# A change to a kernel

A Trainium2 kernel in raw Bass. Each change is traced through the code before it is run; then its result is given, and at the end why.

## The inputs

From the reference program:

~~~python
D_MODEL = 1024
BATCH = 1
SEQ = 256
DEPTH = 2
HEAD_DIM = 64
FOX_HEADS = 4
SB_HEADS = 4
MLA_HEADS = 4
MLA_Q_RANK = 256
MLA_KV_RANK = 128
MLA_NOPE_DIM = 64
MLA_ROPE_DIM = 32
MLA_V_DIM = 128
ROPE_THETA = 10000.0
BLOCK_Q = 128
FOX_W = FOX_HEADS * HEAD_DIM
SB_W = SB_HEADS * HEAD_DIM
MLA_W = MLA_HEADS * MLA_V_DIM
MIX_W = FOX_W + SB_W + MLA_W
IN_SPLITS = (FOX_W, FOX_W, FOX_W, FOX_HEADS, SB_W, SB_W, SB_W, MLA_Q_RANK, MLA_KV_RANK, MLA_ROPE_DIM)
IN_W = sum(IN_SPLITS)
PEER_HEADS = 8
PEER_NKEYS = 128
PEER_EXPERTS = PEER_NKEYS * PEER_NKEYS
PEER_QDIM = 128
PEER_TOPK = 16
TOKEN_CHUNK = 128
PLE_DIM = 256
EPS = 1e-6
kernel_name = "hymba_fox_stickbreak_mla_peer_trunk"
_drawn_inputs = setup_inputs
def setup_inputs(seed: int = 0) -> dict:
    key = jax.random.key(seed)
    ks = jax.random.split(key, 24)
    f32 = jnp.float32
    def normal(k, shape, scale):
        return jax.random.normal(k, shape, f32) * scale
    def gain(k, shape):
        return 1.0 + 0.02 * jax.random.normal(k, shape, f32)
    return {
        "x": normal(ks[0], (BATCH, SEQ, D_MODEL), 1.0),
        "p": normal(ks[1], (DEPTH, BATCH, SEQ, PLE_DIM), 1.0),
        "positions": jnp.broadcast_to(jnp.arange(SEQ, dtype=jnp.int32), (BATCH, SEQ)),
        "norm_mix_g": gain(ks[2], (DEPTH, D_MODEL)),
        "w_in": normal(ks[3], (DEPTH, D_MODEL, IN_W), D_MODEL ** -0.5),
        "b_forget": jax.random.uniform(ks[4], (DEPTH, FOX_HEADS), f32, 1.0, 5.0),
        "mla_q_norm_g": gain(ks[5], (DEPTH, MLA_Q_RANK)),
        "w_uq": normal(ks[6], (DEPTH, MLA_Q_RANK, MLA_HEADS * (MLA_NOPE_DIM + MLA_ROPE_DIM)), MLA_Q_RANK ** -0.5),
        "mla_kv_norm_g": gain(ks[7], (DEPTH, MLA_KV_RANK)),
        "w_ukv": normal(ks[8], (DEPTH, MLA_KV_RANK, MLA_HEADS * (MLA_NOPE_DIM + MLA_V_DIM)), MLA_KV_RANK ** -0.5),
        "mix_out_norm_g": gain(ks[9], (DEPTH, MIX_W)),
        "w_o": normal(ks[10], (DEPTH, MIX_W, D_MODEL), MIX_W ** -0.5),
        "norm_ffn_g": gain(ks[11], (DEPTH, D_MODEL)),
        "peer_w_query": normal(ks[12], (DEPTH, D_MODEL, PEER_HEADS * PEER_QDIM), D_MODEL ** -0.5),
        "peer_sub_keys": normal(ks[13], (DEPTH, PEER_HEADS, 2, PEER_NKEYS, PEER_QDIM // 2), (PEER_QDIM // 2) ** -0.5),
        "peer_u": normal(ks[14], (DEPTH, PEER_EXPERTS, D_MODEL), D_MODEL ** -0.5),
        "peer_v": normal(ks[15], (DEPTH, PEER_EXPERTS, D_MODEL), PEER_HEADS ** -0.5),
        "w_ple": normal(ks[16], (DEPTH, PLE_DIM, D_MODEL), PLE_DIM ** -0.5),
        "ple_norm_g": gain(ks[17], (DEPTH, D_MODEL)),
        "w_ple_gate": normal(ks[18], (DEPTH, D_MODEL, D_MODEL), D_MODEL ** -0.5),
        "final_norm_g": gain(ks[19], (D_MODEL,)),
    }
def setup_inputs(seed=0):
    import zlib
    import numpy as np
    out = dict(_drawn_inputs(seed))
    spreads = {}
    factors = {'mla_q_norm_g': 2.987, 'ple_norm_g': 24.427, 'final_norm_g': 8.086}
    for name, (base, spread) in spreads.items():
        noise = np.random.default_rng([zlib.crc32(name.encode()), seed]).standard_normal(out[name].shape)
        drawn = base * np.exp(spread * noise) if base else spread * noise
        out[name] = __import__('jax').numpy.asarray(drawn.astype(out[name].dtype))
    for name, factor in factors.items():
        out[name] = (out[name] * factor).astype(out[name].dtype)
    return out
~~~

## The kernel

This version passes the check below. Parts that the changes do not touch are left out, as marked.

~~~python
from contextlib import ExitStack
import numpy as np
import concourse.bass as bass
from concourse import mybir
ALU = mybir.AluOpType
ACT = mybir.ActivationFunctionType
AX_X = mybir.AxisListType.X
F32 = mybir.dt.float32
I32 = mybir.dt.int32
U32 = mybir.dt.uint32
P = 128
D = 1024
KT = D // P
SEQ, TILES, DEPTH = 256, 2, 2
STEPS = DEPTH * TILES
HEADS, HD = 4, 64
NOPE, ROPE, VD = 64, 32, 128
QK = NOPE + ROPE
QR, KVR = 256, 128
# ... lines 20 to 26 left out
WRING, WSLOT = 3, 2048
# ... lines 28 to 39 left out
C_ID, C_LE, C_GT, C_STRICT, C_LATER, C_BLOCK, C_FREQ, C_IOTA, C_ONE = 0, 128, 256, 384, 512, 640, 704, 720, 736
C_W = 737
HALF_P, HALF_D = P // 2, D // 2
TILES_PE = [(0, 0), (1, 1), (1, 0), (0, 1)]
G_MIX, G_Q, G_KV, G_OUT, G_PLE, G_FFN, G_W = 0, 8, 10, 11, 19, 27, 35
# ... lines 45 to 132 left out
        turn = Shares(stream, w)
# ... lines 134 to 158 left out
def trunk(nc, x, p_t, pos, gains, forget_b, ffn_g, final_g, w_in, w_latent, w_out, w_query, keys,
          rows, w_ple, w_gate, consts, out):
    with ExitStack() as ctx:
        def sb(name, shape, dt=F32):
            return ctx.enter_context(nc.sbuf_tensor(name, shape, dt))
        def sem(name):
            return ctx.enter_context(nc.semaphore(name))
        ring = sb("ring", [P, RING, 2 * D])
        wring = sb("wring", [P, WRING, WSLOT])
        h = sb("h", [P, TILES, D])
        hT = sb("hT", [P, KT, P])
        y = sb("y", [P, D])
        xc = sb("xc", [P, 2, D])
        wa = sb("wa", [P, 2048])
        wb = sb("wb", [P, 2048])
        cst = sb("cst", [P, C_W])
        gn = sb("gn", [P, DEPTH, G_W])
        fb = sb("fb", [P, DEPTH, HEADS])
# ... lines 177 to 179 left out
        lifts = sb("lifts", [P, TILES, D])
# ... lines 181 to 198 left out
        inv = sb("inv", [P, 4, 3])
        top_v = sb("top_v", [P, 2 * PH, TOPK])
        top_i = sb("top_i", [P, 2 * PH, TOPK], U32)
        best_v = sb("best_v", [P, PH, TOPK])
        gsum = sb("gsum", [P, 2, PH])
# ... lines 204 to 209 stand in the diff
        diag = sb("diag", [P, RING, HALF_P])
        acc = ctx.enter_context(nc.psum_tensor("acc", [P, 2, 512], F32))
        bank = [ctx.enter_context(nc.psum_tensor(f"bank{i}", [P, 512], F32)) for i in range(6)]
        ident = cst[:, C_ID:C_ID + P]
        tri_le = cst[:, C_LE:C_LE + P]
        tri_gt = cst[:, C_GT:C_GT + P]
        ones = cst[:, C_ONE:C_ONE + 1].broadcast_to([P, P])
        strict = cst[:, C_STRICT:C_STRICT + P]
        not_later = cst[:, C_LATER:C_LATER + P]
        iota = cst[:, C_IOTA:C_IOTA + TOPK]
        block_id = cst[:, C_BLOCK:C_BLOCK + HALF_P]
# ... lines 221 to 223 left out
        logb = wb[:, 0:1024].rearrange("p (t c) -> p t c", t=2)
        lom = wb[:, 1024:2048].rearrange("p (t c) -> p t c", t=2)
        mla_s = wb[:, 1024:2048].rearrange("p (h k) -> p h k", h=HEADS)
        gate_s = wb[:, 0:1024]
        qTs = wb[:, 256:768].rearrange("p (g two c) -> p g two c", g=2, two=2)
        qTf = wb[:].rearrange("p (g x) -> p g x", g=2)[:, :, 768:1024].rearrange("p g (two c) -> p g two c", two=2)
        query_room = wb[:, 256:1024], wb[:, 1792:2048]
        gain_blocks = wa[:, 0:1024].rearrange("p (k c) -> p k c", k=KT)
        final_gain = held[:, 2, 0:D]
        lat = wa[:, 512:512 + QR + KVR]
        latT = wa[:, 0:3 * P].rearrange("p (k c) -> p k c", k=3)
        rot = wb[:, 0:(HEADS + 1) * ROPE].rearrange("p (h c) -> p h c", h=HEADS + 1)
        rot_p = wa[:, 1024:1024 + 4 * (HEADS + 1) * HALF].rearrange("p (i h c) -> p i h c", i=4, h=HEADS + 1)
# ... lines 237 to 242 stand in the diff
        part_f, part_id = (y[:, i * 256:(i + 1) * 256].rearrange("p (h two k) -> p h two k", two=2, h=PH) for i in range(2))
        part_i = part_f.bitcast(U32)
        best_f, spare_f = (y[:, 256 + i * 128:256 + (i + 1) * 128].rearrange("p (h k) -> p h k", h=PH) for i in range(2))
        best_i = best_f.bitcast(U32)
        pT = tuple(lifts[:, 1, i * 512:(i + 1) * 512].rearrange("p (a s) -> p a s", a=2) for i in range(DEPTH))
        kTf = (kTf0[:], lifts[:, 0, 0:256].rearrange("p (g c) -> p g c", g=2))
        kTs = (kTs0[:], lifts[:, 0, 256:512].rearrange("p (g c) -> p g c", g=2))
# ... lines 250 to 258 left out
        sig_tail = wb[:, 0:1024].rearrange("p (r n) -> p r n", r=2)
        turned_tail = ((bank[0][:, 0:256], bank[0][:, 256:512]), (bank[1][:, 0:256], acc[:, 0, 0:256]))
        gate_parts = (bank[3], acc[:, 1, :])
# ... lines 262 to 276 left out
        def score(hp, s):
            hd, half = divmod(hp, 2)
            b, col = divmod(hd, 4)
            if s == 0:
# ... lines 281 to 287 stand in the diff
        held_keys_in = sem("held_keys_in")
        first_gain_in = sem("first_gain_in")
        final_gain_in = sem("final_gain_in")
        gain_blocks_ready = sem("gain_blocks_ready")
# ... lines 292 to 312 left out
        zeroed = sem("zeroed")
        angles_ready = sem("angles_ready")
        trig_ready = sem("trig_ready")
        normed = sem("normed")
# ... lines 317 to 320 left out
        cum_copied = sem("cum_copied")
        slab_in = [sem(f"slab_in{k}") for k in range(KT)]
        slab_used = sem("slab_used")
        latent_r = sem("latent_r")
        ple_r = sem("ple_r")
        heads_ready = sem("heads_ready")
        forget_in = sem("forget_in")
        forget_ln = sem("forget_ln")
        latents_left = sem("latents_left")
        logf_ready = sem("logf_ready")
        cum_ready = sem("cum_ready")
        latent_turned = sem("latent_turned")
# ... lines 333 to 389 left out
        def front_banks(s):
            return [acc[:, 0, :], acc[:, 1, :], bank[4][:, :], bank[5][:, :]] if s == 1 else [b[:, :] for b in bank[2:6]]
        def waiter(eng):
            seen = {}
            def next_of(s, n=1):
                seen[s.name] = seen.get(s.name, 0) + n
                eng.wait_ge(s, seen[s.name])
            return next_of
        @block.sync
        def _(sp):
# ... lines 400 to 408 stand in the diff
                load(ring[:, k, 0:IN_W], w_in[0, k * P:(k + 1) * P, :], slab_in[k])
                if k == 1:
                    load(h[:, 1, :], x[P:2 * P, :], x_in[1])
# ... lines 412 to 422 left out
            def load_out(l):
                for k in range(OUT_HELD, KT // 2):
                    load(slab(KT // 2 + k - OUT_HELD), source["out"](l, k), held_in[KT // 2 + k - OUT_HELD])
            def load_p(l):
                load(pT[l], p_t[l * 2 * P:(l + 1) * 2 * P, :].rearrange("(a p) s -> p a s", p=P), pT_in[l])
            for n, (kind, k, s) in enumerate(order):
# ... lines 429 to 431 left out
                if n == 0:
                    load(held_latent[:], source["latent"](0, 0), held_latent_in)
                if n == WRING:
                    for i in range(KT // 2):
                        load(slab(i), source["query"](0, i), held_in[i])
                    load(held_keys[:], source["keys"](0, 0), held_keys_in)
# ... lines 438 to 440 left out
                if (kind, k, s) == ("in", 6, TILES):
                    sp.wait_ge(latent_done, TILES)
                    load(held_latent[:], source["latent"](1, 0), held_latent_in)
                if (kind, k, s) == ("in", 4, TILES):
                    load_out(1)
                if (kind, k, s) == ("out", 0, TILES):
                    for i in range(KT // 2):
                        load(slab(i), source["query"](1, i), held_in[i])
                    load(held_keys[:], source["keys"](1, 0), held_keys_in)
                if (kind, k, s) == ("gate", 2, STEPS - 2):
                    sp.wait_ge(query_ready, len(CHUNKS[0]) + 2 * (STEPS - 1))
                    load_p(1)
                    load(slab(0), source["ple"](l, 0), held_in[0])
                    load(slab(1), source["gate"](l, KEPT), held_in[1])
                src = source[kind](l, k)
                if len(src.shape) == 3:
                    dst = wring[:, n % WRING, :].rearrange("p (a n) -> p a n", a=2)
                else:
                    dst = wring[:, n % WRING, 0:src.shape[1]]
                sp.dma_start(dst, src).then_inc(weight_in[n % WRING], 16)
                if n == WRING - 1:
                    load_out(0)
                    load(xc[:, 0, :], ffn_g[0].partition_broadcast(P), first_gain_in)
            sp.wait_ge(ids_ready, chunks_until(STEPS - 1))
            sp.wait_ge(row_used, (STEPS - 1) * PAIRS + 1)
            load(final_gain, final_g.partition_broadcast(P), final_gain_in)
            for c in range(2):
                load(gain_tail[rows_of(c), :], final_g[cols_of(c)].partition_broadcast(HALF_P), gain_tail_in)
# ... lines 469 to 476 left out
        def _(pool):
# ... lines 478 to 495 left out
        def _(pe):
# ... lines 497 to 505 left out
            def experts(step, k):
# ... lines 507 to 509 left out
                if step == STEPS - 1 and k >= WHOLE:
                    r = (k - WHOLE) // TAIL
                    for c in range(2):
                        last = pe.matmul(acc[rows_of(c), r, :], diag[:, j, :], ring[:, j, D:][:, cols_of(c)],
# ... lines 514 to 516 left out
                for r, c in TILES_PE:
                    last = pe.matmul(acc[rows_of(c), r, :], diag[rows_of(r), j, :], ring[rows_of(r), j, D:][:, cols_of(c)],
                                     start=False, stop=True, skip_group_check=True)
                last.then_inc(row_used, 1)
            def begin(w):
# ... lines 522 to 524 left out
                else:
                    next_of(heads_ready, 6)
                for r, c in TILES_PE:
                    pe.matmul(acc[rows_of(c), r, :], block_id[rows_of(r), :], h[rows_of(r), w % 2, cols_of(c)],
                              start=True, stop=True, skip_group_check=True)
            def turn_half(src, half):
                for k in range(half * KT // 2, (half + 1) * KT // 2):
                    last = pe.transpose(bank[half][:, k % 4 * P:k % 4 * P + P], src[:, k * P:(k + 1) * P], ident)
                last.then_inc(turned, 1)
            def turn_rows(src):
                for half in range(2):
                    turn_half(src, half)
            def project(s, part, k, w, hT_s):
                b = front_banks(s)
# ... lines 539 to 550 left out
            def head_scores(s, qT, kT, width, fox):
                l, t = layer_tile(s)
                for kt in range(t + 1):
                    for hd in range(HEADS):
                        o = bank[kt][:, hd * P:(hd + 1) * P]
                        keys_at = slice(kt * P, (kt + 1) * P)
                        if fox:
                            pe.matmul(o, qT[:, hd // 2, hd % 2, :], kT[kt][:, hd // 2, :], start=True, stop=False)
                            last = pe.matmul(o, ident[:, hd:hd + 1].broadcast_to([P, P]), FT[:, keys_at],
                                             start=False, stop=True)
                        else:
                            last = pe.matmul(o, qT[0:width, hd, :], kT[kt][0:width, hd, :], start=True, stop=True)
                last.then_inc(scored, 1)
            def turn_probs(s, src):
                l, t = layer_tile(s)
                next_of(probs_ready, HEADS)
                for kt in range(t + 1):
                    for hd in range(HEADS):
                        last = pe.transpose(bank[2 + kt][:, hd * P:(hd + 1) * P], src[:, hd, kt * P:(kt + 1) * P], ident)
                last.then_inc(probs_turned, 1)
            def weigh(s, dst, src, v, width):
                l, t = layer_tile(s)
                for hd in range(HEADS):
                    for kt in range(t + 1):
                        last = pe.matmul(dst[:, hd * width:(hd + 1) * width], src[:, kt, hd * P:(hd + 1) * P],
                                         v(kt, hd), start=(kt == 0), stop=(kt == t))
                last.then_inc(attended, 1)
# ... lines 578 to 588 stand in the diff
                        next_of(hT_ready)
                    if s == 0:
                        pe.wait_ge(slab_in[k], 16)
                        w = ring[:, k, :]
# ... lines 593 to 598 left out
                    elif k == KT - 1:
                        last.then_inc(projected, 1)
                    turn()
            ahead_turn = [0]
# ... lines 603 to 608 stand in the diff
            def columns(first, end):
                if first == 0:
                    next_of(hT_ready, 2)
                for k in range(first, end):
# ... lines 613 to 615 left out
            def sums(s):
# ... lines 617 to 620 left out
                if t:
                    pe.matmul(cum[:, 0:HEADS], ones, logf[:, 0, :], start=False, stop=True)
                last = pe.matmul(cum[0:HEADS, P:2 * P], logf[:, t, :], tri_le, start=True, stop=(t == 0))
                if t:
                    last = pe.matmul(cum[0:HEADS, P:2 * P], logf[:, 0, :], ones, start=False, stop=True)
                last.then_inc(cum_ready, 1)
            def leave(s, turn):
# ... lines 628 to 632 left out
                next_of(normed)
                for k in range(3):
                    last = pe.transpose(turned_lat[:, k * P:(k + 1) * P], lat[:, k * P:(k + 1) * P], ident)
# ... lines 636 to 642 left out
            def turn_group(g):
                next_of(group_in)
                for k in (2 * g, 2 * g + 1):
                    last = pe.transpose(bank[5][:, k * P:(k + 1) * P], y[:, k * P:(k + 1) * P], ident)
                last.then_inc(group_turned, 1)
            def project_out(s, k, between=None):
# ... lines 649 to 655 left out
                for c in range(2):
                    for a in range(2):
                        last = pe.matmul(out_banks(s)[g][0][c][:, :], hT[:, 2 * k + a, :],
                                         w[:, a * D + c * 512:a * D + c * 512 + 512],
# ... lines 660 to 668 left out
            def turn_rest():
                next_of(normed)
                for k in range(KT // 2, KT):
                    last = pe.transpose(bank[2][:, k % 4 * P:k % 4 * P + P], y[:, k * P:(k + 1) * P], ident)
                last.then_inc(turned, 1)
            def query_group(g, first=0, end=KT // 2):
                heads = range(*CHUNKS[0][g])
                for k in range(first, end):
# ... lines 677 to 680 left out
                    for a in range(2):
                        for i, hd in enumerate(heads):
                            last = pe.matmul(query_place(g)[:, i * P:(i + 1) * P],
                                             held[:, k, :][:, a * D + hd * P:a * D + (hd + 1) * P], hT[:, 2 * k + a, :],
# ... lines 685 to 698 left out
            def rest(s, turn):
                l, t = layer_tile(s)
                if s == 1:
                    next_of(heads_ready, 2)
                    pe.wait_ge(scores_read, len(CHUNKS[0]))
                else:
# ... lines 705 to 711 stand in the diff
                for k in range(2):
# ... lines 713 to 718 stand in the diff
                last.then_inc(latent_done, 1)
                turn()
                if s == 0:
                    next_of(cum_copied)
                head_scores(s, qTf, kTf, HD, True)
# ... lines 724 to 726 left out
                for b, src in ((4, qf), (5, kf)):
                    for hd in range(HEADS):
                        last = pe.transpose(bank[b][0:QK, hd * P:(hd + 1) * P], src[:, hd, :], ident)
# ... lines 730 to 734 left out
                for kt in range(t + 1):
                    for pair in range(HEADS // 2):
                        last = pe.matmul(bank[kt][:, pair * 2 * P:(pair + 1) * 2 * P], kTs[kt][:, pair, :],
                                         qTs[:, pair, :, :], start=True, stop=True)
# ... lines 739 to 748 left out
                weigh(s, bank[4], probsT, lambda kt, hd: vf[kt][:, hd * HD:(hd + 1) * HD], HD)
                next_of(lom_ready)
                for kt in range(t + 1):
                    last = pe.matmul(bank[2 + kt][:, :], tri_gt, lom[:, kt, :], start=True, stop=(kt == t))
                    for later in range(kt + 1, t + 1):
                        last = pe.matmul(bank[2 + kt][:, :], ones, lom[:, later, :], start=False, stop=(later == t))
# ... lines 755 to 764 left out
                weigh(s, bank[4][:, 256:512], soft, lambda kt, hd: vs[kt][:, hd * HD:(hd + 1) * HD], HD)
# ... lines 766 to 782 left out
                if s > 0:
                    next_of(normed)
                    turn_rows(y)
# ... lines 786 to 793 left out
                if s > 0:
                    next_of(gain_blocks_ready)
                    next_of(gain_room)
                    for c in range(2):
                        last = pe.matmul(bank[2 + c][:, :], ones, wa[:, c * 512:(c + 1) * 512], start=True, stop=True)
# ... lines 799 to 924 left out
            def tail(row):
# ... lines 926 to 962 left out
                for at, dst in zip((0, TAIL_COLS), gate_parts):
                    gates(1, 0, KT, dst, TAIL_COLS, at)
# ... lines 965 to 969 left out
        def _(act):
            next_of = waiter(act)
            def experts(step, k):
# ... lines 973 to 981 left out
                act.activation(act_w[:, j:j + 1], g, ACT.Copy,
                               scale=gel[:, j:j + 1]).then_inc(weighted, 1)
                act.wait_ge(weighted, n + 1)
                act.activation(diag[:, j, :], block_id, ACT.Copy, scale=act_w[:, j:j + 1]).then_inc(diag_ready, 1)
# ... lines 986 to 990 left out
            def exps(s, src, slot, scale):
                l, t = layer_tile(s)
                next_of(peak_ready)
                for hd in range(HEADS):
                    act.activation(src[:, hd, 0:(t + 1) * P], src[:, hd, 0:(t + 1) * P], ACT.Exp,
                                   bias=peak[:, slot, hd:hd + 1], scale=scale,
                                   accum_out=den[:, slot, hd:hd + 1]).then_inc(probs_ready, 1)
            def copy_probsT(s):
                l, t = layer_tile(s)
                next_of(probs_turned)
                for kt in range(t + 1):
                    act.activation(probsT[:, kt, :], bank[2 + kt][:, :], ACT.Copy).then_inc(probsT_ready, 1)
            def copy_heads(s, groups=2):
                l, t = layer_tile(s)
                here = slice(t * P, (t + 1) * P)
                for b, qT, kT in list(zip(front_banks(s), (qTf, qTs), (kTf, kTs)))[0:groups]:
                    q2 = b[:, 0:256].rearrange("p (g c) -> p g c", g=2)
                    for half in range(2):
                        r = slice(half * HD, (half + 1) * HD)
                        act.activation(qT[r, :, half, :], q2[r, :, :], ACT.Copy).then_inc(heads_ready, 1)
                    act.activation(kT[t], b[:, 256:512].rearrange("p (g c) -> p g c", g=2),
                                   ACT.Copy).then_inc(heads_ready, 1)
            ahead_turn = [0]
            def ahead():
                n = ahead_turn[0]
                ahead_turn[0] += 1
                if n == 1:
# ... lines 1018 to 1020 left out
                    act.activation(table_spare[:], ident[:, 0:1], ACT.Exp).then_inc(act_done, 1)
# ... lines 1022 to 1027 left out
            def leave(s, turn):
                l, t = layer_tile(s)
                if s == 0:
                    act.wait_ge(zeroed, 3)
# ... lines 1032 to 1036 left out
                if s > 1:
                    wait_products(act, "in", s)
                next_of(forget_in)
                act.activation(zf[:, 2, :], zf[:, 1, :], ACT.Exp, scale=-1.0).then_inc(act_done, 1)
# ... lines 1041 to 1053 stand in the diff
                turn()
            def rest(s, turn):
                l, t = layer_tile(s)
                here = slice(t * P, (t + 1) * P)
# ... lines 1058 to 1062 left out
                r = inv[:, 1, 1:2]
                for c in range(2):
                    kv = bank[3 + c][:, 0:384].rearrange("p (h c) -> p h c", h=2)
                    act.activation(kf[:, 2 * c:2 * c + 2, 0:NOPE], kv[:, :, 0:NOPE], ACT.Copy, scale=r).then_inc(latent_copied, 1)
                    act.activation(vm[t][:, 2 * c:2 * c + 2, :], kv[:, :, NOPE:NOPE + VD], ACT.Copy,
                                   scale=r).then_inc(latent_copied, 1)
                if s == 0:
                    q3 = bank[2][:, 0:384].rearrange("p (h c) -> p h c", h=HEADS)
                    next_of(rot_left)
                    act.activation(qf[:, :, 0:NOPE], q3[:, :, 0:NOPE], ACT.Copy, scale=inv[:, 1, 0:1]).then_inc(latent_copied, 1)
# ... lines 1073 to 1076 left out
                for kt in range(t + 1):
                    act.activation(lom[:, kt, :], bank[kt][:, :], ACT.Abs, scale=FOX_SCALE).then_inc(act_done, 1)
                next_of(act_done, t + 1)
                for kt in range(t + 1):
                    act.activation(lom[:, kt, :], lom[:, kt, :], ACT.Exp, scale=-1.0).then_inc(act_done, 1)
# ... lines 1082 to 1086 left out
                act.activation(qTm[0:QK, :, :], bank[4][0:QK, :].rearrange("p (h c) -> p h c", h=HEADS),
                               ACT.Copy).then_inc(full_ready, 1)
                act.activation(kTm[t][0:QK, :, :], bank[5][0:QK, :].rearrange("p (h c) -> p h c", h=HEADS),
                               ACT.Copy).then_inc(full_ready, 1)
# ... lines 1091 to 1103 left out
                for _ in (HOPS + REST)[11:-1]:
# ... lines 1105 to 1107 left out
                for c in range(2) if s else ():
                    next_of(query_half)
                    act.activation(queryT[:, 4 * c:4 * c + 4, :], bank[2 + c][:, :].rearrange("p (h c) -> p h c", h=4),
                                   ACT.Copy).then_inc(query_ready, 1)
                turn()
            def copy_query(g):
# ... lines 1114 to 1117 left out
                act.activation(queryT[:, query_slot(a, 0):query_slot(a, 0) + z - a, :],
                               query_place(g).rearrange("p (h c) -> p h c", h=z - a), ACT.Copy).then_inc(query_ready, 1)
            def choose(s, c, turn):
# ... lines 1121 to 1125 left out
                for _ in CHOOSE[4:]:
                    turn()
                if s == 1 and c < 2:
# ... lines 1129 to 1132 left out
                    for half in range(2):
                        act.activation(lifts[:, c, half * 512:(half + 1) * 512], bank[2 + half][:, :],
                                       ACT.Copy).then_inc(lift_copied, 1)
            def gate_exps(s, c):
                next_of(gate_in)
                hs = gate_heads(s, c)
                if hs:
                    if (s, c) == (0, 0):
                        next_of(scale_ready)
                    act.activation(best_v[:, hs], best_v[:, hs], ACT.Exp,
                                   scale=ffn_r[:, s % 2:s % 2 + 1]).then_inc(gate_exp, 1)
# ... lines 1144 to 1146 left out
            def begin(w):
                if w == 0:
                    act.activation(table_spare[:], ident[:, 0:1], ACT.Gelu).then_inc(act_done, 1)
# ... lines 1150 to 1154 left out
                    act.wait_ge(zeroed, 5)
# ... lines 1156 to 1158 left out
                for c in range(2):
                    act.activation(h[rows_of(1), (w - 1) % 2, cols_of(c)], acc[rows_of(c), 1, :],
                                   ACT.Copy).then_inc(acc_read_act, 1)
            def embed(s, turn):
                for _ in embed_turns(s):
                    turn()
                act.activation(table_spare[:], ident[:, 0:1], ACT.Sigmoid).then_inc(act_done, 1)
                next_of(act_done)
                next_of(ple_r)
                for c in range(2):
# ... lines 1169 to 1172 left out
                    act.activation(gate_s[:, c * 512:(c + 1) * 512], bank[2 + c][:, :], ACT.Sigmoid,
                                   scale=inv[:, 1, 0:1]).then_inc(sig_ready, 1)
            def lift(s):
                if s == STEPS - 1:
                    for r in range(2):
                        act.activation(xc_tail[1][rows_of(r), :], xc[rows_of(1), 1, :], ACT.Copy).then_inc(xc_tail_ready, 1)
            def tail(row):
                for i in range(TAIL):
                    row(i)
                act.activation(table_spare[:], ident[:, 0:1], ACT.Sigmoid).then_inc(act_done, 1)
# ... lines 1183 to 1185 left out
                act.activation(sig_tail[:, 0, :], bank[2][:, :], ACT.Sigmoid, scale=ffn_r[:, 0:1]).then_inc(tail_sig, 1)
                for i, part in enumerate(gate_parts):
                    act.wait_ge(tail_gated, 2 + i)
                    act.activation(sig_tail[:, 1, i * TAIL_COLS:(i + 1) * TAIL_COLS], part[:, 0:TAIL_COLS], ACT.Sigmoid,
                                   scale=ffn_r[:, 1:2]).then_inc(tail_sig, 1)
                act.wait_ge(tail_scaled, 1)
                act.activation(result_tail[:, 0, :], sig_tail[:, 0, :], ACT.Copy, scale=inv[:, 1, 0:1]).then_inc(act_done, 1)
# ... lines 1193 to 1198 left out
        def _(dve):
            next_of = waiter(dve)
            def link(ins):
                ins.then_inc(dve_done, 1)
                next_of(dve_done)
            def experts(step, k):
# ... lines 1205 to 1213 left out
                dve.tensor_tensor_reduce(out=u, in0=u, in1=x, scale=1.0, scalar=0.0,
                                         op0=ALU.mult, op1=ALU.add, accum_out=pre[:, j:j + 1]).then_inc(dotted, 1)
            def rsqrt(n, done=dve_done, half=ssq, at=0):
                v = half[:, at:at + n]
                g, a, b = (inv[:, i, at:at + n] for i in range(1, 4))
                link(dve.tensor_scalar(g.bitcast(U32), v.bitcast(U32), 1, None, ALU.logical_shift_right))
                link(dve.tensor_scalar(g.bitcast(I32), g.bitcast(I32), -1.0, float(0x5ef759df - 2 ** 31), ALU.mult, ALU.add))
                for i in range(3):
                    if n == 1 and half is ssq:
                        link(dve.tensor_scalar(b, g, g, v, ALU.mult, ALU.mult))
                    else:
                        link(dve.tensor_tensor(a, g, g, ALU.mult))
                        link(dve.tensor_tensor(b, a, v, ALU.mult))
                    last = dve.scalar_tensor_tensor(out=g, in0=b, scalar=1.5, in1=g, op0=ALU.subtract, op1=ALU.mult)
                    s = done if i == 2 else dve_done
                    last.then_inc(s, 1)
                    next_of(s)
            def half_mean(out, src, i, size, share):
                return dve.tensor_tensor_reduce(out=out, in0=src, in1=src, scale=0.5 / size, scalar=0.5 * EPS * share,
                                                op0=ALU.mult, op1=ALU.add, accum_out=ssq[:, i:i + 1])
            def squares(src, i, junk, size, share=1.0):
                link(half_mean(junk, src, i, size, share))
            def norm_rows(src):
                squares(src, 0, y[:, :], D)
                rsqrt(1)
                dve.tensor_scalar(y[:, :], src, inv[:, 1, 0:1], None, ALU.mult).then_inc(normed, 1)
            def copy_hT(gain, hT=hT):
                for c in range(2):
                    next_of(turned)
                    src = bank[c][:, :].rearrange("p (k c) -> p k c", k=4)
                    if gain is None:
                        ins = dve.tensor_copy(hT[:, 4 * c:4 * c + 4, :], src)
                    else:
                        g = gain[:, 4 * c:4 * c + 4].unsqueeze(2).broadcast_to([P, 4, P])
                        ins = dve.tensor_tensor(hT[:, 4 * c:4 * c + 4, :], src, g, ALU.mult)
                    ins.then_inc(hT_ready, 1)
            def peaks(s, dst, slot, scale, fox):
                l, t = layer_tile(s)
                next_of(scored)
                for kt in range(t + 1):
                    src = bank[kt][:, :].rearrange("p (h k) -> p h k", h=HEADS)
                    o = dst[:, :, kt * P:(kt + 1) * P]
                    later = strict.unsqueeze(1).broadcast_to([P, HEADS, P])
                    if fox:
                        link(dve.tensor_tensor(o, src, F8[:, :].unsqueeze(2).broadcast_to([P, HEADS, P]), ALU.add))
                        if kt == t:
                            link(dve.scalar_tensor_tensor(out=o, in0=later, scalar=NEG, in1=o, op0=ALU.mult, op1=ALU.add))
                    elif kt == t:
                        link(dve.scalar_tensor_tensor(out=o, in0=later, scalar=NEG, in1=src, op0=ALU.mult, op1=ALU.add))
                    else:
                        link(dve.tensor_copy(o, src))
                link(dve.tensor_reduce(peak[:, slot, :], dst[:, :, 0:(t + 1) * P], AX_X, ALU.max))
                dve.tensor_scalar(peak[:, slot, :], peak[:, slot, :], -scale, None, ALU.mult).then_inc(peak_ready, 1)
            def copy_group(g, l):
                k = 2 * g
                next_of(group_turned)
                gain = gn[:, l, G_OUT + k:G_OUT + k + 2].unsqueeze(2).broadcast_to([P, 2, P])
                dve.tensor_tensor(hT[:, k:k + 2, :], bank[5][:, k * P:(k + 2) * P].rearrange("p (k c) -> p k c", k=2),
                                  gain, ALU.mult).then_inc(group_hT, 1)
            def normalised(dst, src, slot, width):
                next_of(probs_ready, HEADS)
                link(dve.reciprocal(den[:, slot, :], den[:, slot, :]))
                dve.tensor_tensor(dst, src.rearrange("p (h c) -> p h c", h=HEADS),
                                  den[:, slot, :].unsqueeze(2).broadcast_to([P, HEADS, width]),
                                  ALU.mult).then_inc(group_in, 1)
            def angles():
                link(dve.tensor_copy(posf[:], posi[:]))
                for t in range(TILES):
                    link(dve.tensor_scalar(ang[:, t, :], cst[:, C_FREQ:C_FREQ + HALF], posf[:, t:t + 1], None, ALU.mult))
                magic = 1.5 * 2.0 ** 23
                link(dve.tensor_scalar(turns_n[:], ang[:], float(1 / (2 * np.pi)), magic, ALU.mult, ALU.add))
                link(dve.tensor_scalar(turns_n[:], turns_n[:], magic, None, ALU.subtract))
                rest = 2 * np.pi
                for bits in (6, 14, 22, None):
                    part = float(np.float32(rest)) if bits is None else float(np.floor(rest * 2.0 ** (bits - 0)) / 2.0 ** (bits - 0))
                    rest -= part
                    link(dve.scalar_tensor_tensor(out=ang[:].rearrange("p t c -> p (t c)"),
                                                  in0=turns_n[:].rearrange("p t c -> p (t c)"), scalar=-part,
                                                  in1=ang[:].rearrange("p t c -> p (t c)"), op0=ALU.mult, op1=ALU.add))
# ... lines 1293 to 1298 left out
                dve.tensor_scalar(n2, n2, -1.0, float(np.pi / 2), ALU.mult, ALU.add).then_inc(angles_ready, 1)
            def front(s, turn):
                l, t = layer_tile(s)
                if s == 0:
# ... lines 1303 to 1314 stand in the diff
                else:
                    for _ in FRONT[1:]:
                        turn()
                if s:
                    for a in query_room:
                        dve.memset(a, 0.0).then_inc(zeroed, 1)
            ahead_turn = [0]
            def ahead():
# ... lines 1323 to 1332 stand in the diff
                l, t = layer_tile(s)
                if s == 0:
                    dve.wait_ge(projected, 1)
                elif s == 1:
                    dve.wait_ge(slab_used, KT)
                else:
# ... lines 1339 to 1358 stand in the diff
                    forgets(s)
                rsqrt(2, latent_r)
                if s > 0:
                    forgets(s)
                turn()
                next_of(cum_ready)
                cum = leave_banks(s)[0]
                link(dve.tensor_scalar(F8[:], cum[:, 0:HEADS], 1.0 / FOX_SCALE, None, ALU.mult))
                dve.tensor_scalar(FT[0:HEADS, t * P:(t + 1) * P], cum[0:HEADS, P:2 * P], -1.0 / FOX_SCALE, None,
# ... lines 1368 to 1380 stand in the diff
                dve.scalar_tensor_tensor(out=logf[:, t, :], in0=zf[:, 0, :], scalar=0.0, in1=zf[:, 2, :], op0=ALU.min,
                                         op1=ALU.subtract).then_inc(logf_ready, 1)
            def rest(s, turn):
# ... lines 1384 to 1388 left out
                r = inv[:, 1, 0:1]
                dve.tensor_scalar(rot[:, 0:HEADS, :], q3[:, :, NOPE:QK], r, None, ALU.mult).then_inc(rot_left, 1)
# ... lines 1391 to 1395 left out
                x1, x2 = rot[:, :, 0:HALF], rot[:, :, HALF:ROPE]
                c_, s_ = (a[:, t, :].unsqueeze(1).broadcast_to([P, HEADS + 1, HALF]) for a in (cos, sin))
# ... lines 1398 to 1401 left out
                link(dve.tensor_tensor(rotated[:, :, HALF:ROPE], rot_p[:, 2], rot_p[:, 3], ALU.add))
                dve.tensor_copy(qf[:, :, NOPE:QK], rotated[:, 0:HEADS, :])
                dve.tensor_copy(kf[:, :, NOPE:QK],
                                rotated[:, HEADS:HEADS + 1, :].broadcast_to([P, HEADS, ROPE])).then_inc(rotated_ready, 1)
# ... lines 1406 to 1411 left out
                for kt in range(t + 1):
# ... lines 1413 to 1415 left out
                    link(dve.scalar_tensor_tensor(out=lom[:, kt, :], in0=b, scalar=-FOX_SCALE, in1=logb[:, kt, :],
                                                  op0=ALU.mult, op1=ALU.add))
                    if kt == 0:
                        turn()
                strict4 = strict.unsqueeze(1).broadcast_to([P, HEADS, P])
# ... lines 1421 to 1423 left out
                link(dve.tensor_tensor(logb3, logb3, not_later.unsqueeze(1).broadcast_to([P, HEADS, P]), ALU.add))
# ... lines 1425 to 1427 left out
                normalised(y[:, 0:256].rearrange("p (h c) -> p h c", h=HEADS), bank[4][:, 0:256], 0, HD)
                next_of(rest_ready)
                for kt in range(t + 1):
                    ins = dve.tensor_tensor(logb[:, kt, :], logb[:, kt, :], bank[2 + kt][:, :], ALU.add)
# ... lines 1432 to 1440 left out
                if s == 0:
                    next_of(group_in, 2)
                    for i in range(2):
                        squares(y[:, i * 256:(i + 1) * 256], i, wa[:, 512:768], 256)
                    rsqrt(2)
# ... lines 1446 to 1453 left out
                dve.tensor_tensor(y[:, 512:1024].rearrange("p (h c) -> p h c", h=HEADS),
                                  bank[5][:, :].rearrange("p (h c) -> p h c", h=HEADS),
                                  den[:, 1, :].unsqueeze(2).broadcast_to([P, HEADS, VD]), ALU.mult).then_inc(normed, 1)
                turn()
                turn()
                if s == 0:
                    next_of(turned)
                    dve.tensor_tensor(hT[:, KT // 2:, :], bank[2][:, :].rearrange("p (k c) -> p k c", k=4),
                                      gn[:, l, G_OUT + KT // 2:G_OUT + KT].unsqueeze(2).broadcast_to([P, 4, P]),
# ... lines 1463 to 1488 left out
                if s == 0:
                    for a in query_room:
                        dve.memset(a, 0.0).then_inc(zeroed, 1)
# ... lines 1492 to 1497 left out
            def add_out(s, i):
# ... lines 1499 to 1505 left out
                for c in range(2):
# ... lines 1507 to 1516 left out
                    if i == 2:
# ... lines 1518 to 1520 left out
                        dve.tensor_tensor(xs[:, c * 512:(c + 1) * 512], part, gain, ALU.mult).then_inc(normed, 1)
            def scale_rows(s):
# ... lines 1523 to 1526 left out
                scale = dve.tensor_copy(ffn_r[:, s % 2:s % 2 + 1], inv[:, 1, 0:1])
                if s == 0:
                    scale.then_inc(scale_ready, 1)
# ... lines 1530 to 1571 left out
            def pick(s, c, turn):
# ... lines 1573 to 1617 left out
                dve.tensor_scalar(ids[:, s % 2, cols].rearrange("p (h k) -> p h k", h=n), a, float(l * EXPERTS), None, ALU.add).then_inc(ids_ready, 1)
# ... lines 1619 to 1630 left out
            def begin(w):
# ... lines 1632 to 1635 left out
                for c in range(2):
                    dve.tensor_copy(h[rows_of(0), (w - 1) % 2, cols_of(c)], acc[rows_of(c), 0, :]).then_inc(acc_read, 1)
# ... lines 1638 to 1682 left out
            def tail(row):
                def copy(r):
                    dve.wait_ge(row_used, STEPS * PAIRS - TAIL * (1 - r))
                    for half in range(2):
                        cols = slice(half * 256, (half + 1) * 256)
                        dve.tensor_copy(h_tail[:, r, cols], acc[:, r, cols]).then_inc(tail_copied, 1)
                    dve.wait_ge(tail_copied, 2 * r + 2)
                    tail_square(h_tail[:, r, :], r)
                def tail_square(src, i, share=0.5):
                    half_mean(wb[:, 1024:1024 + src.shape[1]], src, i, D, share).then_inc(tail_squares, 1)
                    next_of(tail_squares)
                def gains(r):
                    gain = gn[:, 1, G_PLE:G_PLE + KT].rearrange("p (c j) -> p j c", c=2)
                    for half in range(2):
# ... lines 1697 to 1700 left out
                        dst = hT[:, 4 * r + 2 * half:4 * r + 2 * half + 2, :].rearrange("p j (c n) -> p j c n", c=2)
                        dve.tensor_tensor(dst, src, gain[:, js, :].unsqueeze(3).broadcast_to([P, 2, 2, HALF_P]),
                                          ALU.mult).then_inc(tail_hT, 1)
                def keep_r():
                    next_of(tail_total)
                    rsqrt(2, half=bank[0][:, 0:2])
                    dve.tensor_copy(ffn_r[:, 0:2], inv[:, 1, 0:2]).then_inc(tail_r, 1)
                def add(r, made, cols, i):
# ... lines 1709 to 1755 left out
def kernel(x, p, positions, norm_mix_g, w_in, b_forget, mla_q_norm_g, w_uq, mla_kv_norm_g, w_ukv,
# ... lines 1757 to 1763 left out
    gains = np.concatenate([slabs(norm_mix_g), slabs(mla_q_norm_g), slabs(mla_kv_norm_g),
# ... lines 1765 to 1794 left out
~~~

## The check

Each version is built for the chip and then run in the instruction-level simulator with its race detector on. The run must end, and the outputs must be finite and agree with the reference within bounds. A version can fail by a data race, a semaphore race, a deadlock, NaN or inf, wrong values, a read of memory that it has not written, or a refusal by the build. The simulator fills memory that was never written with NaN and refuses most reads of bytes that still belong to an earlier tile.

## Change 1, to the kernel above

~~~diff
--- before.py
+++ after.py
@@ -204,6 +204,7 @@
         gate = sb("gate", [P, 2, PAIRS])
         ids = sb("ids", [P, 2, PAIRS], I32)
         table_spare = sb("table_spare", [P, 1])
+        first_r = sb("first_r", [P, 1])
         pre = sb("pre", [P, RING])
         gel = sb("gel", [P, RING])
         act_w = sb("act_w", [P, RING])
@@ -237,6 +238,7 @@
         rotated = wa[:, 1600:1600 + (HEADS + 1) * ROPE].rearrange("p (h c) -> p h c", h=HEADS + 1)
         qf = wb[:, 1024:1024 + HEADS * QK].rearrange("p (h c) -> p h c", h=HEADS)
         kf = wb[:, 1408:1408 + HEADS * QK].rearrange("p (h c) -> p h c", h=HEADS)
+        first_diag, first_row = wb[:, 1024:1024 + P], wb[:, 1024 + P:1024 + 2 * P]
         qTm = y[:, 512:1024].rearrange("p (h c) -> p h c", h=HEADS)
         sin, cos = ang, turns_n
         top_f = top_i[:].bitcast(F32)
@@ -281,7 +283,11 @@
                 return bank[half][:, col * P:(col + 1) * P]
             return bank[4 * half + b][:, col * P:(col + 1) * P]
         x_in = [sem(f"x_in{t}") for t in range(TILES)]
+        ident_in = sem("ident_in")
+        gains_in = sem("gains_in")
         consts_in = sem("consts_in")
+        row_scale = sem("row_scale")
+        row_scale_turned = sem("row_scale_turned")
         small_in = sem("small_in")
         pT_in = [sem(f"pT_in{l}") for l in range(DEPTH)]
         held_latent_in = sem("held_latent_in")
@@ -400,9 +406,10 @@
             def load(dst, src, s):
                 sp.dma_start(dst, src).then_inc(s, 16)
             load(h[:, 0, :], x[0:P, :], x_in[0])
+            load(cst[:, 0:P], consts[:, 0:P], ident_in)
+            load(gn[:], gains, gains_in)
             load(ring[:, 0, 0:IN_W], w_in[0, 0:P, :], slab_in[0])
-            load(cst[:], consts, consts_in)
-            load(gn[:], gains, consts_in)
+            load(cst[:, P:], consts[:, P:], consts_in)
             load(fb[:], forget_b.partition_broadcast(P), small_in)
             load(posi[:], pos, small_in)
             for k in range(1, KT):
@@ -578,11 +585,14 @@
             def front(s, turn):
                 if s == 0:
                     pe.wait_ge(zeroed, 1)
-                    for _ in range(4):
+                    for _ in range(2):
                         pe.matmul(bank[5][:, :], wb[:, 256:384], wb[:, 256:768], start=True, stop=True)
-                    pe.wait_ge(consts_in, 32)
-                next_of(normed)
-                turn_rows(y)
+                    pe.wait_ge(ident_in, 16)
+                    pe.wait_ge(x_in[0], 16)
+                    turn_rows(h[:, 0, :])
+                else:
+                    next_of(normed)
+                    turn_rows(y)
                 turn()
                 for k in range(KT):
                     if k % (KT // 2) == 0:
@@ -603,6 +613,10 @@
             def ahead():
                 n = ahead_turn[0]
                 ahead_turn[0] += 1
+                if n == 2:
+                    pe.wait_ge(consts_in, 16)
+                    pe.wait_ge(row_scale, 1)
+                    pe.matmul(acc[:, 0, 0:P], ones, first_diag, start=True, stop=True).then_inc(row_scale_turned, 1)
                 if n == 3:
                     next_of(normed)
                     turn_rows(y)
@@ -705,7 +719,7 @@
                     next_of(latT_ready)
                     if s > 0:
                         next_of(cum_copied)
-                    next_of(heads_ready, 8)
+                    next_of(heads_ready, 8 if s else 5)
                 if t == 0:
                     next_of(held_latent_in, 16)
                 w = held_latent
@@ -713,6 +727,7 @@
                     pe.matmul(bank[2][:, 0:384], latT[:, k, :], w[:, k * 384:(k + 1) * 384], start=(k == 0), stop=(k == 1))
                 if s == 0:
                     sums(0)
+                    next_of(heads_ready, 3)
                 for c in range(2):
                     last = pe.matmul(bank[3 + c][:, 0:384], latT[:, 2, :], w[:, 768 + c * 384:768 + (c + 1) * 384],
                                      start=True, stop=True)
@@ -1041,13 +1056,12 @@
                 next_of(act_done)
                 if s:
                     act.activation(zf[:, 2, :], zf[:, 2, :], ACT.Ln, bias=1.0).then_inc(forget_ln, 1)
-                if s != 1:
-                    if s:
-                        act.wait_ge(zeroed, 3 + 2 * s)
-                    copy_heads(s, 2 if s else 1)
+                if s > 1:
+                    act.wait_ge(zeroed, 3 + 2 * s)
+                    copy_heads(s)
                 next_of(latents_left)
                 for dst, b in zip((vf, vs), front_banks(s)[2:]):
-                    act.activation(dst[t], b[:, 0:256], ACT.Copy).then_inc(heads_ready, 1)
+                    act.activation(dst[t], b[:, 0:256], ACT.Copy, scale=1.0 if s else first_r[:, 0:1]).then_inc(heads_ready, 1)
                 if s == 0:
                     act.activation(zf[:, 2, :], zf[:, 2, :], ACT.Ln, bias=1.0).then_inc(forget_ln, 1)
                 turn()
@@ -1303,12 +1317,17 @@
                     for a in (*query_room, FT[:]):
                         dve.memset(a, 0.0).then_inc(zeroed, 1)
                     dve.wait_ge(zeroed, 3)
-                    dve.wait_ge(x_in[0], 16)
-                norm_rows(h[:, t, :])
-                if s == 0:
-                    dve.wait_ge(consts_in, 32)
-                turn()
-                copy_hT(gn[:, l, G_MIX:G_MIX + KT])
+                    dve.wait_ge(gains_in, 16)
+                    copy_hT(gn[:, l, G_MIX:G_MIX + KT])
+                    turn()
+                    squares(h[:, 0, :], 0, y[:, :], D)
+                    rsqrt(1)
+                    link(dve.tensor_copy(first_r[:, 0:1], inv[:, 1, 0:1]))
+                    dve.tensor_scalar(first_diag, ident, first_r[:, 0:1], None, ALU.mult).then_inc(row_scale, 1)
+                else:
+                    norm_rows(h[:, t, :])
+                    turn()
+                    copy_hT(gn[:, l, G_MIX:G_MIX + KT])
                 if s == TILES:
                     for c in range(NEAR, len(CHUNKS[1])):
                         pick(1, c, turn)
@@ -1323,10 +1342,13 @@
                 n = ahead_turn[0]
                 ahead_turn[0] += 1
                 if n == 1:
+                    dve.wait_ge(x_in[1], 16)
+                    norm_rows(h[:, 1, :])
+                    dve.wait_ge(row_scale_turned, 1)
+                    link(dve.tensor_copy(first_row, acc[:, 0, 0:P]))
+                    dve.wait_ge(consts_in, 16)
                     dve.wait_ge(small_in, 32)
                     angles()
-                    dve.wait_ge(x_in[1], 16)
-                    norm_rows(h[:, 1, :])
                 if n == 4:
                     copy_hT(gn[:, 0, G_MIX:G_MIX + KT], hT_next)
             def leave(s, turn):
@@ -1339,20 +1361,31 @@
                     wait_products(dve, "in", s)
                 b4, b5 = front_banks(s)[2:]
                 z = zf[:, 0, :]
-                link(dve.tensor_tensor(z, b4[:, 256:260], fb[:, l, :], ALU.add))
+                if s == 0:
+                    link(dve.scalar_tensor_tensor(out=z, in0=b4[:, 256:260], scalar=first_r[:, 0:1], in1=fb[:, l, :],
+                                                  op0=ALU.mult, op1=ALU.add))
+                else:
+                    link(dve.tensor_tensor(z, b4[:, 256:260], fb[:, l, :], ALU.add))
                 dve.scalar_tensor_tensor(out=zf[:, 1, :], in0=z, scalar=-1.0, in1=z, op0=ALU.mult,
                                          op1=ALU.max).then_inc(forget_in, 1)
-                link(dve.tensor_copy(lat[:, 0:QR], b5[:, 256:512]))
-                dve.tensor_copy(lat[:, QR:], b4[:, 260:388]).then_inc(normed, 1)
-                dve.tensor_copy(rot[:, HEADS, :], b4[:, 388:420]).then_inc(latents_left, 1)
+                if s == 0:
+                    link(dve.tensor_scalar(lat[:, 0:QR], b5[:, 256:512], first_r[:, 0:1], None, ALU.mult))
+                    dve.tensor_scalar(lat[:, QR:], b4[:, 260:388], first_r[:, 0:1], None, ALU.mult).then_inc(normed, 1)
+                    dve.tensor_scalar(rot[:, HEADS, :], b4[:, 388:420], first_r[:, 0:1], None, ALU.mult).then_inc(latents_left, 1)
+                else:
+                    link(dve.tensor_copy(lat[:, 0:QR], b5[:, 256:512]))
+                    dve.tensor_copy(lat[:, QR:], b4[:, 260:388]).then_inc(normed, 1)
+                    dve.tensor_copy(rot[:, HEADS, :], b4[:, 388:420]).then_inc(latents_left, 1)
                 next_of(latents_left)
                 if s == 0:
-                    stick_heads()
+                    first_heads(0, qTf, kTf)
                 turn()
                 next_of(latent_turned)
                 dve.tensor_tensor(latT[:], leave_banks(s)[1][:, 0:384].rearrange("p (k c) -> p k c", k=3),
                                   gn[:, l, G_Q:G_Q + 3].unsqueeze(2).broadcast_to([P, 3, P]),
                                   ALU.mult).then_inc(latT_ready, 1)
+                if s == 0:
+                    first_heads(1, qTs, kTs)
                 squares(lat[:, 0:QR], 0, wa[:, 1024:1024 + QR], QR)
                 squares(lat[:, QR:], 1, wa[:, 1024:1024 + KVR], KVR)
                 if s == 0:
@@ -1368,13 +1401,15 @@
                                   ALU.mult).then_inc(cum_copied, 1)
                 next_of(cum_copied)
                 turn()
-            def stick_heads():
-                b = front_banks(0)[1]
+            def first_heads(i, qT, kT):
+                b = front_banks(0)[i]
                 q2 = b[:, 0:256].rearrange("p (g c) -> p g c", g=2)
                 for half in range(2):
                     r = slice(half * HD, (half + 1) * HD)
-                    dve.tensor_copy(qTs[r, :, half, :], q2[r, :, :]).then_inc(heads_ready, 1)
-                dve.tensor_copy(kTs[0], b[:, 256:512].rearrange("p (g c) -> p g c", g=2)).then_inc(heads_ready, 1)
+                    dve.tensor_tensor(qT[r, :, half, :], q2[r, :, :], first_row[r, :].unsqueeze(1).broadcast_to([HD, 2, P]),
+                                      ALU.mult).then_inc(heads_ready, 1)
+                dve.tensor_tensor(kT[0], b[:, 256:512].rearrange("p (g c) -> p g c", g=2),
+                                  first_row.unsqueeze(1).broadcast_to([P, 2, P]), ALU.mult).then_inc(heads_ready, 1)
             def forgets(s):
                 l, t = layer_tile(s)
                 next_of(forget_ln)
~~~

### Trace

1. The diff, hunk by hunk.
   - New `first_r` [P,1].
   - New views `first_diag` = `wb[:,1024:1152]` and `first_row` = `wb[:,1152:1280]`.
   - New semaphores `ident_in`, `gains_in`, `row_scale`, `row_scale_turned`.
   - SP splits the constants into columns 0:128 and 128:737, and loads the gains on their own semaphore.
   - PE `front(0)`: two warm-up matmuls, then raw `h[:,0,:]` is transposed without `normed`.
   - PE `ahead` n==2: a matmul into `acc[:,0,0:P]`.
   - PE `rest(0)`: the wait on `heads_ready` for 8 becomes 5 and, later, 3.
   - ACT `leave`: `copy_heads` for s==0 goes; the V copies scale by `first_r`.
   - DVE `front(0)`: `copy_hT` comes first, then the row scale and the diagonal.
   - DVE `ahead` n==1: norm of tile 1, copy of `first_row`, then the angles.
   - DVE `leave(0)`: latents are scaled, and `first_heads` runs twice.

2. Loads. Does every reader of the split constants have a wait? PE transposes after `pe.wait_ge(ident_in, 16)` and `x_in[0]`. DVE reads `ident` for `first_diag` with no wait of its own, but `copy_hT` has waited on `turned`, which PE raises only after its `ident_in` wait. `gn` is covered by `dve.wait_ge(gains_in, 16)`. `ones` is read at n==2 after `consts_in` 16, and `C_FREQ` by `angles()` after the same wait. One DMA now feeds `consts_in`, so 16 is its whole count. Any wait for 32 in an omitted line cannot be judged; both printed ones were changed. Closed for the printed lines.

3. `normed` counts. DVE formerly raised it at `norm_rows(h0)` and PE consumed it in `front(0)`; both are gone. The first rise now comes from tile 1 at n==1, and PE's first `next_of(normed)` is at n==3. The rise in `leave(0)` is the second, and PE's `leave` asks for the second. The counts match.

4. Can the n==1 and n==2 waits form a cycle? DVE order: two `copy_hT` halves, n=0, `squares`, `rsqrt`, `first_r`, `row_scale` = 1, then n==1: `norm_rows(h1)` with `normed` = 1, then the wait on `row_scale_turned`. PE order: transposes, n=0, k=0, n=1, k=1, n==2 waiting `row_scale` 1, then n==3 waiting `normed` 1. The DVE items PE needs all come before DVE's wait, so there is no cycle.

5. Bytes of the new buffers. The memsets of `query_room` cover `wb` 256:1024 and 1792:2048, missing 1024:1280. `qTs` is 256:768 and `qTf` is 768:1024 and 1792:2048, so `first_heads` does not overwrite its own factor. `qf` (1024:1408) does overlay `first_row`; ACT writes it after `next_of(rot_left)`, which DVE raises in `rest`, after both `first_heads` calls. DVE is strict FIFO by the Trainium skill's TensorE page. PE also cannot feed the kv products to ACT before all 8 `heads_ready` rises. `kf` starts at 1408. No overlap is left open.

6. The matmul into `acc[:,0,0:P]`: the ones are broadcast on the stationary side, so out[m,n] = `first_diag[n,n]` = r[n], with `start=True`. DVE reads it after `row_scale_turned`. Tile 1's `front_banks(1)` also uses `acc[:,0,:]`, but `columns` begins with `next_of(hT_ready, 2)`, raised by DVE at n==4 after the linked copy. Ordered.

7. Banks 0 and 1. At n==3 PE rewrites both after waiting `normed`, raised on DVE after both reads of `copy_hT` and a chain of linked operations. Closed.

8. Values. Raw x times gain is projected, and r multiplies afterwards: `z` = b4·r + forget bias, the three latent pieces by `first_r`, V by ACT's `scale`, and Q and K with tokens along the free axis by `first_row`. Each of the nine products of tile 0 that are used gets exactly one r. In `first_heads`, the half-slices put in0 (PSUM) and in1 (SBUF) at the same partitions 0 or 64, with one PSUM input, which is legal by the Trainium skill's PSUM page.

9. `heads_ready` for s==0. Who raises it now? DVE: `first_heads(0, ...)` by 3 and `first_heads(1, ...)` by 3. ACT: `dst[t]` for `vf` and `vs`, 2. Total 8. Before, PE asked for 8 at once, which only the complete set could meet.

10. Now PE asks `next_of(heads_ready, 8 if s else 5)`: the value 5. The intended set is three from the first DVE call and two from ACT. Can another set meet it? DVE goes on from `first_heads(0)` through `next_of(latent_turned)`, raises `latT_ready`, then issues `first_heads(1)` with no wait for PE's 5. PE's `latent_turned` follows `normed`, a DVE semaphore. ACT's two copies follow `next_of(latents_left)` on another queue. With ACT late, 3 + 2 from `first_heads(1)` also gives 5, and 3+1+1 is a further case. Nothing printed orders ACT's rises before DVE's second group, or that group after PE's wait.

11. Could an omitted line order them? PE's `leave` between `normed` and the transposes has printed neighbours, and lines 636 to 642 are omitted; a wait on ACT's V copies there could use `heads_ready`, but its first 8 at s==0 are all consumed in `rest`. No other printed semaphore is raised by those copies. The `forget_ln` rise comes after them but is consumed by DVE in `forgets(s)`, which follows `first_heads(1)`. So the order is not forced.

12. Does it hurt data? The wait guards `bank[2]`, last read by `first_heads(0)`, and `latT_ready` already orders that. The second wait, reaching 8, covers bank 3 and ACT's read of bank 4 before the kv products. The data stay right; the fault lies in the wait itself, satisfied by different increments.

13. Other printed partial waits on this semaphore: s==1 takes 2, and `begin` takes 6, with all increments of those from ACT alone, so the mix is new. The counts give no deadlock, since 5 + 3 = 8.

14. Forecast: values, memory and progress hold up; the ambiguous threshold of 5 on a semaphore raised by two unordered engines is expected to be reported as a semaphore race.

Verdict before the run: it fails with a semaphore race (chance of passing: 14 in 100).

### Result

The version failed with a semaphore race.

~~~text
SemaphoreRace: PE (I-2390) waits for semaphore $171 heads_ready >= 5, which can be met by Activation (I-6349) (incremented it to 4), Activation (I-6350) (incremented it to 5) and also by DVE (I-10048) (incremented it to 6), DVE (I-10049) (incremented it to 7), DVE (I-10050) (incremented it to 8): on hardware the wait may pass after either.
~~~

## Trying a fix

Step 10 found it: `heads_ready >= 5` may count the two ACT rises or two of DVE's second three. For tile 0 `latT_ready` already frees `bank[2]`, so the repair drops the partial wait and takes all 8 before `bank[3]` and `bank[4]` are rewritten, leaving the totals unchanged.

~~~diff
--- before.py
+++ after.py
@@ -720,5 +720,5 @@
                     if s > 0:
                         next_of(cum_copied)
-                    next_of(heads_ready, 8 if s else 5)
+                        next_of(heads_ready, 8)
                 if t == 0:
                     next_of(held_latent_in, 16)
@@ -728,5 +728,5 @@
                 if s == 0:
                     sums(0)
-                    next_of(heads_ready, 3)
+                    next_of(heads_ready, 8)
                 for c in range(2):
                     last = pe.matmul(bank[3 + c][:, 0:384], latT[:, 2, :], w[:, 768 + c * 384:768 + (c + 1) * 384],
~~~

All eight rises of tile 0 are now needed at once, and PE's running count is 8 afterwards as before. The query product still starts before `first_heads(1)` need end. `sums(0)` likely waits for `logf_ready`, which follows both `first_heads` calls and ACT's V copies. The risks are that `sums(0)` relied on the dropped wait, or that a fault in another part of the change was hidden behind this first message. Chance of passing: 80 in 100.

The patched version passed the check.

The patch cures the fault: it removes the ambiguous wait, and the one left needs all eight rises. The run confirms this in the simulator only; the patched version was not run on a chip. Of the change it gives up only tile 0's partial wait on `heads_ready`: the query product still need not wait for `first_heads(1)`. The forecast guessed at left-out lines for `sums(0)`. The pass shows no race there, but not which wait orders it.

## Why change 1 failed

The deciding rule is the message's: a wait may not be satisfiable by different increments that nothing orders. The second DVE group waits for neither ACT's copies nor PE's wait, so it was ordered after neither. Before the change ACT and DVE also shared `heads_ready`, but one wait for all eight rises left no choice of increments.

On a chip the wait of the failing version can really pass without ACT's copies. Whether its data would suffer there is unclear: `sums(0)` runs between its two waits, and its bank and opening lines are left out.

The trace in hindsight. The forecast was right. Step 10 decided it, with the right increments and engines.

Step 8 is false in one count: "Each of the nine products". There are ten: z, three latent pieces, two V, and Q and K of both head groups.

Step 12's "The data stay right" was unproven from the printed lines, since `sums(0)` stands between the waits and its bank is not printed. The patched version has no wait on `heads_ready` before `sums(0)` at tile 0 and passed, which supports the step for the simulator. Step 13's claim for s==1 and `begin` rests on left-out lines, as does step 4's pairing of turns.

The patched version's pass settles, for the simulator, the doubts on values, memory and deadlock in steps 2 to 8, as those lines are the same there.

To carry over. When a wait for the full count of a semaphore raised by two or more engines or DMAs is split into partial waits, check that each partial value can be reached by one set of increments only, or that the other raisers are ordered after the wait or after the increments it counts.
